# Re-ordering of Vector and Scalar engine work: norm statistics, and the hand-over into and first trips of the closing output-projection loop

A Trainium2 kernel in Tile, reviewed for correctness before it was run.

## The reference

~~~python
import jax, jax.numpy as jnp
from jax import lax
import numpy as np
D_MODEL = 1024
BATCH = 1
SEQ = 2048
DEPTH = 1
DEC_BATCH = 1
DEC_SEQ = 64
PAST_LEN = 4096
CHUNK = 64
QBLK = 128
SB_HEADS = 8
SB_HEAD_DIM = 128
SB_WIDTH = SB_HEADS * SB_HEAD_DIM
POOL_WINDOWS = (2, 4, 8, 16)
POOL_GROUPS = len(POOL_WINDOWS)
POOL_WIDTH = D_MODEL
POOL_GROUP_DIM = POOL_WIDTH // POOL_GROUPS
POOL_BUF = max(POOL_WINDOWS) - 1
IN_COLS = 4 * SB_WIDTH + 2 * POOL_WIDTH + 2 * D_MODEL
EPS = 1e-6
kernel_name = "stickbreak_pool_gated_hybrid_step"
def rmsnorm(x, g):
    xf = x.astype(jnp.float32)
    y = xf * lax.rsqrt(jnp.mean(xf * xf, axis=-1, keepdims=True) + EPS)
    return (y * g.astype(jnp.float32)).astype(x.dtype)
def split_proj(h, w_in):
    z = h @ w_in
    offs = np.cumsum([SB_WIDTH] * 4 + [POOL_WIDTH] * 2).tolist()
    q, k, v, ga, u, gb, mg = jnp.split(z, offs, axis=-1)
    b, t = h.shape[0], h.shape[1]
    hs = (b, t, SB_HEADS, SB_HEAD_DIM)
    return q.reshape(hs), k.reshape(hs), v.reshape(hs), ga, u, gb, mg
def stick_breaking(q, k, v, q_start):
    b, tq = q.shape[0], q.shape[1]
    tk = k.shape[1]
    z = jnp.einsum('bqhd,bkhd->bhqk', q, k,
                   preferred_element_type=jnp.float32) * (SB_HEAD_DIM ** -0.5)
    qpos = q_start + jnp.arange(tq)
    kpos = jnp.arange(tk)
    mask = kpos[None, :] < qpos[:, None]
    log_beta = jax.nn.log_sigmoid(z)
    log_1m = jnp.where(mask, log_beta - z, 0.0)
    after = lax.cumsum(log_1m, axis=3, reverse=True) - log_1m
    a = jnp.where(mask, jnp.exp(log_beta + after), 0.0)
    out = jnp.einsum('bhqk,bkhd->bqhd', a, v.astype(jnp.float32))
    return out.astype(q.dtype).reshape(b, tq, SB_WIDTH)
def multi_scale_pool(u, buf, pos_start, w_pool, pool_scale):
    b, t = u.shape[0], u.shape[1]
    ext = jnp.concatenate([buf.astype(u.dtype), u], axis=1).astype(jnp.float32)
    cs = jnp.cumsum(ext, axis=1)
    cs = jnp.concatenate([jnp.zeros_like(cs[:, :1]), cs], axis=1)
    pos = pos_start + jnp.arange(t)
    uf = u.astype(jnp.float32)
    outs = []
    for g, w in enumerate(POOL_WINDOWS):
        sl = slice(g * POOL_GROUP_DIM, (g + 1) * POOL_GROUP_DIM)
        hi = cs[:, POOL_BUF + 1:POOL_BUF + 1 + t, sl]
        lo = cs[:, POOL_BUF + 1 - w:POOL_BUF + 1 - w + t, sl]
        cnt = jnp.minimum(pos + 1, w).astype(jnp.float32)[None, :, None]
        outs.append((hi - lo) / cnt - uf[..., sl])
    p = jnp.concatenate(outs, axis=-1).astype(u.dtype)
    p = jnp.einsum('btgc,gcd->btgd', p.reshape(b, t, POOL_GROUPS, POOL_GROUP_DIM), w_pool)
    return p.reshape(b, t, POOL_WIDTH) * pool_scale
def merge_out(x, att, ga, pb, gb, mg, w_br_a, w_br_b, w_out):
    y_a = (att * jax.nn.silu(ga)) @ w_br_a
    y_b = (pb * jax.nn.silu(gb)) @ w_br_b
    gate = jax.nn.sigmoid(mg)
    m = gate[..., :D_MODEL] * y_a + gate[..., D_MODEL:] * y_b
    return x + m @ w_out
def setup_inputs(seed: int = 0) -> dict:
    key = jax.random.key(seed)
    ks = jax.random.split(key, 13)
    f = jnp.float32
    nrm = lambda k, s, sc: jax.random.normal(k, s, f) * sc
    return {
        "x_prompt": nrm(ks[0], (BATCH, SEQ, D_MODEL), 1.0),
        "x_sample": nrm(ks[1], (DEC_BATCH, DEC_SEQ, D_MODEL), 1.0),
        "cache_k": nrm(ks[2], (DEPTH, DEC_BATCH, PAST_LEN, SB_HEADS, SB_HEAD_DIM), 1.0),
        "cache_v": nrm(ks[3], (DEPTH, DEC_BATCH, PAST_LEN, SB_HEADS, SB_HEAD_DIM), 1.0),
        "state_pool": nrm(ks[4], (DEPTH, DEC_BATCH, POOL_BUF, POOL_WIDTH), 1.0),
        "norm_g": 1.0 + nrm(ks[5], (DEPTH, D_MODEL), 0.05),
        "w_in": nrm(ks[6], (DEPTH, D_MODEL, IN_COLS), D_MODEL ** -0.5),
        "w_pool": nrm(ks[7], (DEPTH, POOL_GROUPS, POOL_GROUP_DIM, POOL_GROUP_DIM), POOL_GROUP_DIM ** -0.5),
        "pool_scale": 1.0 + nrm(ks[8], (DEPTH, POOL_WIDTH), 0.1),
        "w_br_a": nrm(ks[9], (DEPTH, SB_WIDTH, D_MODEL), SB_WIDTH ** -0.5),
        "w_br_b": nrm(ks[10], (DEPTH, POOL_WIDTH, D_MODEL), POOL_WIDTH ** -0.5),
        "w_out": nrm(ks[11], (DEPTH, D_MODEL, D_MODEL), D_MODEL ** -0.5),
        "final_g": 1.0 + nrm(ks[12], (D_MODEL,), 0.05),
    }
def reference(x_prompt, x_sample, cache_k, cache_v, state_pool, norm_g, w_in, w_pool,
              pool_scale, w_br_a, w_br_b, w_out, final_g):
    xp, xs = x_prompt, x_sample
    past_len = cache_k.shape[2]
    kp_l, vp_l, pp_l, ks_l, vs_l, ps_l = [], [], [], [], [], []
    for l in range(DEPTH):
        h = rmsnorm(xp, norm_g[l])
        q, k, v, ga, u, gb, mg = split_proj(h, w_in[l])
        n_blk = xp.shape[1] // QBLK
        att = jnp.concatenate(
            [stick_breaking(q[:, i * QBLK:(i + 1) * QBLK], k[:, :(i + 1) * QBLK],
                            v[:, :(i + 1) * QBLK], i * QBLK) for i in range(n_blk)], axis=1)
        zero_buf = jnp.zeros((xp.shape[0], POOL_BUF, POOL_WIDTH), u.dtype)
        pb = multi_scale_pool(u, zero_buf, 0, w_pool[l], pool_scale[l])
        xp = merge_out(xp, att, ga, pb, gb, mg, w_br_a[l], w_br_b[l], w_out[l])
        kp_l.append(k)
        vp_l.append(v)
        pp_l.append(u[:, -POOL_BUF:])
        h = rmsnorm(xs, norm_g[l])
        q, k, v, ga, u, gb, mg = split_proj(h, w_in[l])
        k_all = jnp.concatenate([cache_k[l].astype(k.dtype), k], axis=1)
        v_all = jnp.concatenate([cache_v[l].astype(v.dtype), v], axis=1)
        att = stick_breaking(q, k_all, v_all, past_len)
        buf = state_pool[l].astype(u.dtype)
        pb = multi_scale_pool(u, buf, past_len, w_pool[l], pool_scale[l])
        xs = merge_out(xs, att, ga, pb, gb, mg, w_br_a[l], w_br_b[l], w_out[l])
        ks_l.append(k)
        vs_l.append(v)
        ps_l.append(jnp.concatenate([buf, u], axis=1)[:, -POOL_BUF:])
    y_prompt = rmsnorm(xp, final_g)
    y_sample = rmsnorm(xs, final_g)
    return (y_prompt, y_sample, jnp.stack(kp_l), jnp.stack(vp_l), jnp.stack(pp_l),
            jnp.stack(ks_l), jnp.stack(vs_l), jnp.stack(ps_l))
_drawn_inputs = setup_inputs
def setup_inputs(seed=0):
    import zlib
    import numpy as np
    out = dict(_drawn_inputs(seed))
    spreads = {}
    factors = {'cache_k': 5.235}
    for name, (base, spread) in spreads.items():
        noise = np.random.default_rng([zlib.crc32(name.encode()), seed]).standard_normal(out[name].shape)
        drawn = base * np.exp(spread * noise) if base else spread * noise
        out[name] = __import__('jax').numpy.asarray(drawn.astype(out[name].dtype))
    for name, factor in factors.items():
        out[name] = (out[name] * factor).astype(out[name].dtype)
    return out
~~~

## The kernel before

This version passed the check below.

Parts that the change does not touch are left out, as marked.

~~~python
from contextlib import ExitStack
import concourse.bass as bass
import concourse.tile as tile
from concourse import bass_utils, mybir
from concourse.masks import make_identity
from concourse._compat import with_exitstack
F32 = mybir.dt.float32
F32R = mybir.dt.float32r
AF = mybir.ActivationFunctionType
ALU = mybir.AluOpType
PSUM = bass.MemoryType.PSUM
DRAM = bass.MemoryType.DRAM
P = 128
D = 1024
KT = D // P
H = 8
DH = 128
SEQ = 2048
DEC = 64
PAST = 4096
RA = SEQ // 2 + DEC
RB = SEQ // 2
R = SEQ + DEC
WINDOWS = (2, 4, 8, 16)
BUF = 15
EPS = 1e-6
SCALE = DH ** -0.5
NEG = -1e30
OFF_Q, OFF_K, OFF_V, OFF_GA, OFF_U, OFF_GB, OFF_M = (i * 1024 for i in range(7))
GROUPS_A = ((0, 512), (512, 256), (768, 320))
GROUPS_B = ((0, 512), (512, 512))
FINE_A = ((0, 256), (256, 256), (512, 256), (768, 320))
FINE_B = ((0, 256), (256, 256), (512, 256), (768, 256))
NR = 352
WFORMS = ("b11", "b21", "t2", "t1", "t3", "b22", "t4")
# ... lines 36 to 42 left out
):
# ... lines 44 to 50 left out
    dram = ctx.enter_context(tc.tile_pool(name="dram", bufs=1, space=DRAM))
    aT_d = dram.tile([D, R], F32, name="aT_d")
    bT_d = dram.tile([D, R], F32, name="bT_d")
    gb_d = dram.tile([D, R], F32, name="gb_d")
    sm_d = dram.tile([2 * D, R], F32, name="sm_d")
    mp_d = dram.tile([D, R], F32, name="mp_d")
    m_d = dram.tile([D, R], F32, name="m_d")
    tw_d = dram.tile([3, 4, D // 2, D // 2], F32, name="tw_d")
    const = ctx.enter_context(tc.tile_pool(name="const", bufs=1))
    ident = const.tile([P, P], F32, name="ident")
    make_identity(nc, ident)
    identr = const.tile([P, P], F32R, name="identr")
    rstd = const.tile([P, 17], F32, name="rstd")
    def split(hi, lo, src, eng=None):
        if eng == "v":
            nc.vector.tensor_copy(hi, src)
        else:
            nc.scalar.copy(hi, src)
        (nc.gpsimd if eng == "g" else nc.vector).tensor_tensor(lo, src, hi.bitcast(F32), op=ALU.subtract)
    def rsqrt_of_mean(out, ss, tmp):
        v = tmp[0]
        nc.vector.tensor_scalar(v, ss, 1.0 / D, EPS, op0=ALU.mult, op1=ALU.add)
        nc.scalar.activation(tmp[1], v, AF.Sqrt)
        nc.vector.reciprocal(out, tmp[1])
        nc.vector.tensor_tensor(tmp[1], out, out, op=ALU.mult)
        nc.vector.tensor_tensor(tmp[1], tmp[1], v, op=ALU.mult)
        nc.vector.tensor_scalar(tmp[1], tmp[1], -0.5, 1.5, op0=ALU.mult, op1=ALU.add)
        nc.vector.tensor_tensor(out, out, tmp[1], op=ALU.mult)
    def row_tile(half, i):
        if half == 0 and i == 8:
            return xs, DEC
        r0 = half * 1024 + i * P
# ... lines 83 to 93 left out
    def run(*gens):
        gens = [[g, t, 0.0] for g, t in gens if g is not None]
        while gens:
            g = min(gens, key=lambda x: x[2] / x[1])
# ... lines 98 to 116 left out
    with ExitStack() as front:
        pool = front.enter_context(tc.tile_pool(name="front", bufs=1, side="left"))
        psum = front.enter_context(tc.tile_pool(name="fpsum", bufs=2, space=PSUM))
        sidex = ExitStack()
        side = sidex.enter_context(tc.tile_pool(name="side", bufs=1, side="right"))
        attx = ExitStack()
        attp = attx.enter_context(tc.tile_pool(name="attp", bufs=1, side="right"))
        def stage(name):
            return side.tile([P, 528], F32, name=name, tag="st", bufs=4)
        def outgoing(name):
            return pool.tile([P, 512], F32, name=name, tag="out", bufs=3)
        mask2 = side.tile([P, DEC], F32R, name="mask2")
        ident2 = side.tile([P, DEC], F32, name="ident2")
        pscale = side.tile([P, KT], F32, name="pscale")
        icnt = side.tile([P, 16], F32, name="icnt")
        hist = side.tile([P, KT, BUF], F32, name="hist")
        shist = side.tile([P, KT, BUF], F32, name="shist")
        ss = pool.tile([P, 17], F32, name="ss")
        sq = [pool.tile([P, 17], F32, name=f"sq{i}") for i in range(2)]
        nc.vector.memset(ss, 1.0)
        nc.scalar.activation(sq[0], ss, AF.Sqrt)
        hhi = pool.tile([P, KT, RA], F32R, name="hhi")
        hlo = pool.tile([P, KT, RA], F32R, name="hlo")
        def square_sum(c, b, m, xt):
            jk = attp.tile([P, 528], F32, name="jk", tag="be", bufs=8)
            acc = pool.tile([P, 1], F32, name="acc", tag="acc", bufs=4)
            nc.scalar.activation(jk[0:m, 0:512], xt[0:m, 0:512], AF.Square,
                                 accum_out=ss[0:m, c:c + 1] if b == 0 else acc[0:m])
            if b == 1:
                nc.vector.tensor_tensor(ss[0:m, c:c + 1], ss[0:m, c:c + 1], acc[0:m], op=ALU.add)
        def root(c0, n):
            rsqrt_of_mean(rstd[:, c0:c0 + n], ss[:, c0:c0 + n], [t[:, c0:c0 + n] for t in sq])
        def load_x(half, i, b, t):
            src, m = row_tile(half, i)
            nc.sync.dma_start(t[0:m, 0:512], src[:, b * 512:(b + 1) * 512])
            return m
        def norm_gain():
            g = []
            for b in range(2):
                g.append(attp.tile([P, 528], F32, name="g_bc", tag="be", bufs=8))
                nc.sync.dma_start(g[b][:, 0:512], norm_g[0:1, b * 512:(b + 1) * 512].broadcast_to([P, 512]))
            return g
        def normalise(half, i, b, m, xt, gain):
            c = half * 9 + i
            x = xt[0:m, 0:512]
            if b and c > 1:
                nc.vector.tensor_scalar(x, x, rstd[0:m, c:c + 1], None, op0=ALU.mult)
                nc.gpsimd.tensor_tensor(x, x, gain[b][0:m, 0:512], op=ALU.mult)
            else:
                nc.vector.scalar_tensor_tensor(x, x, rstd[0:m, c:c + 1], gain[b][0:m, 0:512],
                                               op0=ALU.mult, op1=ALU.mult)
        def transposed_h(i, b, m, xt):
            tr = psum.tile([P, 512], F32, name="tr")
# ... lines 170 to 177 left out
        def prepare_x0(i0, i1):
            for i in range(i0, i1):
                m = DEC if i == 8 else P
                if 4 <= i < 8:
                    both = attp.tile([P, 2, 512], F32, name="xt2", tag="v", bufs=4)
                for b in range(2):
                    if i < 4:
                        xt = attp.tile([P, 512], F32, name="xt", tag=("khi", "klo")[b], bufs=4)
# ... lines 186 to 191 left out
                    x0[i, b] = xt
            if not gain0:
                gain0.extend(norm_gain())
            root(i0, i1 - i0)
# ... lines 196 to 210 left out
        def build_h1(i0, i1):
            gain = norm_gain()
            for i in range(i0, i1):
                for b in range(2):
                    xt = attp.tile([P, 528], F32, name="xb", tag="be", bufs=8)
# ... lines 216 to 218 left out
        def load_w(src, kts, width, eng=None):
            whi = pool.tile([P, kts, width], F32R, name="whi", tag="whi", bufs=2)
            wlo = pool.tile([P, kts, width], F32R, name="wlo", tag="wlo", bufs=2)
            sv = src.rearrange("(k p) c -> p k c", p=P)
            step = 512 // width
            for k in range(0, kts, step):
                raw = pool.tile([P, step, width], F32, name="raw", tag="raw", bufs=3)
# ... lines 226 to 228 left out
        def proj(groups, slabs, eng=None):
            ws = [load_w(win[:, col:col + P], KT, P, eng) for col, _ in slabs]
            for g, (c0, n) in enumerate(groups):
                for (whi, wlo), (_, evac) in zip(ws, slabs):
                    ps = psum.tile([P, 512], F32, name="pj")
# ... lines 234 to 245 left out
        def gate_evac(half, dst, row, silu):
            def evac(g, c0, n, ps):
                s = outgoing("sgm")
                nc.scalar.activation(s[:, 0:n], ps[:, 0:n], AF.Sigmoid)
                if silu:
                    nc.vector.tensor_tensor(s[:, 0:n], ps[:, 0:n], s[:, 0:n], op=ALU.mult)
                r0 = half * RA + c0
                nc.sync.dma_start(dst[row:row + P, r0:r0 + n], s[:, 0:n])
# ... lines 254 to 258 left out
        def pool_group(half, gi):
# ... lines 260 to 262 left out
            wraw = pool.tile([P, 2, 256], F32, name="wraw", tag="raw", bufs=3)
            nc.sync.dma_start(wraw, w_pool[0, gi].rearrange("(k p) c -> p k c", p=P))
            wphi = side.tile([P, 2, 256], F32R, name="wphi")
            wplo = side.tile([P, 2, 256], F32R, name="wplo")
            split(wphi, wplo, wraw)
            def pooled(hi, lo, t0, n, ext, start):
                cur, width = ext, 1
                while width < w:
                    nxt = side.tile([P, 528], F32, name=f"s{2 * width}")
                    c0 = BUF - w + 2 * width
                    nc.vector.tensor_tensor(nxt[:, c0:BUF + n], cur[:, c0:BUF + n],
                                            cur[:, c0 - width:BUF + n - width], op=ALU.add)
                    cur, width = nxt, width * 2
                b0 = w if start else 0
                if start:
                    nc.vector.tensor_tensor(cur[:, BUF:BUF + w], cur[:, BUF:BUF + w], icnt[:, 0:w], op=ALU.mult)
                    nc.vector.tensor_tensor(cur[:, BUF:BUF + w], cur[:, BUF:BUF + w], ext[:, BUF:BUF + w],
                                            op=ALU.subtract)
                res = cur[:, BUF + b0:BUF + n]
                nc.vector.scalar_tensor_tensor(res, res, 1.0 / w, ext[:, BUF + b0:BUF + n],
                                               op0=ALU.mult, op1=ALU.subtract)
                split(hi[:, t0:t0 + n], lo[:, t0:t0 + n], cur[:, BUF:BUF + n])
            def evac_u(s):
                c = gi * 2 + s
                def evac(g, c0, n, ps):
                    hi = side.tile([P, 512], F32R, name="phi", tag="qhi", bufs=3)
                    lo = side.tile([P, 512], F32R, name="plo", tag="qlo", bufs=3)
                    parts[s, g] = (hi, lo)
                    ext = stage("ext")
                    last = g == len(groups) - 1
                    npr = min(n, 1024 - c0)
                    if g == 0 and half == 0:
                        nc.gpsimd.memset(ext[:, 0:BUF], 0.0)
                    else:
                        nc.vector.tensor_copy(ext[:, 0:BUF], hist[:, c, :])
                    nc.scalar.copy(ext[:, BUF:BUF + npr], ps[:, 0:npr])
                    nc.vector.tensor_copy(hist[:, c, :], ext[:, npr:npr + BUF])
                    if half == 1 and last:
                        defer(2500, lambda: tail_out(c, hist[:, c, :], pool_prompt))
                    if npr < n:
# ... lines 303 to 307 left out
                        pooled(hi, lo, npr, DEC, es, False)
                    pooled(hi, lo, 0, npr, ext, half == 0 and g == 0)
                    if s == 1:
                        for t in range(2):
                            row, r0 = (gi * 2 + t) * P, half * RA + c0
                            gates[t, g] = attp.tile([P, 528], F32, name="gbl", tag="be", bufs=8)
# ... lines 314 to 317 left out
            def mapped(g, c0, n, s):
                r0 = half * RA + c0
                c = gi * 2 + s
                pb = psum.tile([P, 512], F32, name="z")
# ... lines 322 to 328 left out
                nc.vector.scalar_tensor_tensor(bt[:, 0:n], pb[:, 0:n], pscale[:, c:c + 1], bt[:, 0:n],
                                               op0=ALU.mult, op1=ALU.mult)
                nc.sync.dma_start(bT_d[c * P:(c + 1) * P, r0:r0 + n], bt[:, 0:n])
                return 6 * mm_ns(n)
            yield from proj(groups, [(OFF_U + (gi * 2 + s) * P, evac_u(s)) for s in range(2)])
        def tail_out(c, src, dst):
            tr = psum.tile([P, 512], F32, name="tr")
            nc.tensor.transpose(tr[0:BUF, 0:P], src, ident)
            t = side.tile([P, P], F32, name="tl", tag="sgs", bufs=2)
# ... lines 338 to 340 left out
        def constants():
            nc.vector.tensor_copy(identr, ident)
            mtmp = side.tile([P, P], F32, name="mtmp", tag="sgs", bufs=2)
# ... lines 344 to 351 left out
        def load_state():
# ... lines 353 to 357 left out
            def turned():
                tr = psum.tile([P, 512], F32, name="tr")
# ... lines 360 to 367 left out
        sq_d = [dram.tile([P, DEC], F32, name=f"sq_d{i}") for i in range(H)]
        sg_d = [dram.tile([P, DEC], F32, name=f"sg_d{i}") for i in range(H)]
        sk_d = [dram.tile([P, DEC], F32, name=f"sk_d{i}") for i in range(H)]
        sv_d = [dram.tile([DEC, P], F32, name=f"sv_d{i}") for i in range(H)]
        def kchunk():
            return (attp.tile([P, 512], F32R, name="khi", tag="khi", bufs=4),
                    attp.tile([P, 512], F32R, name="klo", tag="klo", bufs=4))
        def vchunk():
            t = attp.tile([P, 2, 512], F32R, name="v", tag="v", bufs=4)
            return t[:, 0], t[:, 1]
        def natural(src, rows, dst):
            tr = psum.tile([P, 512], F32, name="tr")
# ... lines 380 to 389 left out
        def head_proj(half, hd, fine=False):
# ... lines 391 to 398 left out
            def spill(kind, c, o, src):
                if half == 0:
                    if o == 0:
                        kvd[kind, hd, c] = dram.tile([P, 512], F32, name=f"{kind}d{hd}_{c}")
                    n = src.shape[-1]
                    nc.sync.dma_start(kvd[kind, hd, c][:, o:o + n], src)
            def evac_k(g, c0, n, ps):
# ... lines 406 to 434 left out
            def evac_q(g, c0, n, ps):
                npr = min(n, 1024 - c0)
                blk, b0 = c0h + c0 // 512, c0 % 512
                if b0 == 0:
                    out["q"][blk] = (side.tile([P, 512], F32R, name="qhi", tag="qhi", bufs=3),
                                     side.tile([P, 512], F32R, name="qlo", tag="qlo", bufs=3))
                qhi, qlo = out["q"][blk]
                split(qhi[:, b0:b0 + npr], qlo[:, b0:b0 + npr], ps[:, 0:npr])
                if npr < n:
                    t = side.tile([P, P], F32, name="qsm", tag="sgs", bufs=2)
                    nc.scalar.copy(t[:, 0:DEC], ps[:, npr:n])
                    nc.sync.dma_start(sq_d[hd], t[:, 0:DEC])
            def evac_g(g, c0, n, ps):
                npr = min(n, 1024 - c0)
                blk, b0 = c0h + c0 // 512, c0 % 512
                if b0 == 0:
                    turn[0] += 1
                    out["g"][blk] = side.tile([P, 528], F32, name="sga", tag=f"s{2 << turn[0] % 4}")
                t = out["g"][blk][:, b0:b0 + npr]
                nc.scalar.activation(t, ps[:, 0:npr], AF.Sigmoid)
                nc.vector.tensor_tensor(t, ps[:, 0:npr], t, op=ALU.mult)
                if npr < n:
                    t = side.tile([P, P], F32, name="gsm", tag="sgs", bufs=2)
                    nc.scalar.activation(t[:, 0:DEC], ps[:, npr:n], AF.Sigmoid)
                    nc.vector.tensor_tensor(t[:, 0:DEC], ps[:, npr:n], t[:, 0:DEC], op=ALU.mult)
                    nc.sync.dma_start(sg_d[hd], t[:, 0:DEC])
            if fine:
# ... lines 462 to 471 left out
        def weights_of_block(z, off, carry, diag=False, be=None):
            if be is None:
                be = attp.tile([P, 528], F32, name="be", tag="be", bufs=8)
            om = attp.tile([P, 513], F32, name="om", tag="om", bufs=3)
            nc.scalar.activation(om[:, off:512], z[:, off:512], AF.Sigmoid, scale=-SCALE)
            nc.scalar.activation(be[:, off:512], z[:, off:512], AF.Sigmoid, scale=SCALE)
            if carry is None:
                nc.gpsimd.memset(om[:, 512:513], 1.0)
            else:
# ... lines 481 to 484 left out
            rev = om[:, off:513][:, ::-1]
            nc.vector.tensor_tensor_scan(rev, rev, rev, 1.0, op0=ALU.mult, op1=ALU.bypass)
            nxt = attp.tile([P, 1], F32, name="carry", tag="carry", bufs=10)
            nc.gpsimd.tensor_copy(nxt, om[:, off:off + 1])
            nc.vector.tensor_tensor(be[:, off:512], be[:, off:512], om[:, off + 1:513], op=ALU.mult)
            return be, nxt
        def split_weights():
            t = attp.tile([P, 2, 512], F32R, name="a", tag="a", bufs=2)
            return t[:, 0], t[:, 1]
        class Stream:
# ... lines 495 to 506 left out
            def scores(self, n):
# ... lines 508 to 510 left out
                for cc in range(2 * self.half - 1, -1, -1):
                    if cc in out["k"]:
                        continue
                    for kind, chunk in (("k", kchunk), ("v", vchunk)):
                        raw = attp.tile([P, 512], F32, name=f"{kind}back", tag=f"{kind}raw", bufs=2)
# ... lines 516 to 522 left out
                z = psum.tile([P, 512], F32, name="z")
# ... lines 524 to 530 left out
            def transposes(self, n):
                hd, qb, c, j = self.units[n]
                i0 = j if c == qb else 0
                tr = psum.tile([P, 512], F32, name="tr")
# ... lines 535 to 541 left out
            def products(self, n):
# ... lines 543 to 546 left out
                if first:
                    self.acc = psum.tile([P, 512], F32, name="att")
# ... lines 549 to 553 left out
                if last:
                    o = outgoing("ao")
                    nc.scalar.copy(o, self.acc)
                    nc.gpsimd.tensor_tensor(o, o, heads[self.half, hd]["g"][qb][:, 0:512], op=ALU.mult)
                    r0 = self.half * RA + (qb - 2 * self.half) * 512
                    nc.sync.dma_start(aT_d[hd * P:(hd + 1) * P, r0:r0 + 512], o)
                return 3 * mm_ns(512 - s.start)
            def steps(self, hd):
                end = len(self.units)
                while self.n < end + 5 and (hd is None or (self.n < end and self.units[self.n][0] == hd)):
                    n = self.n
                    self.n += 1
# ... lines 566 to 571 left out
        def sample_stream():
            units = [(hp, c) for hp in range(H // 2) for c in range(PAST // 512, -1, -1)]
            NEW = PAST // 512
            st = {}
            qs, gs, accs, carry = {}, {}, {}, {}
            def keys(n):
# ... lines 578 to 580 left out
                if c == NEW:
                    t = attp.tile([P, 2, 2, DEC], F32, name="sin", bufs=1)
# ... lines 583 to 585 left out
                    gs[hp] = attp.tile([P, 2, DEC], F32, name="sgin", bufs=2)
                    for hh in range(2):
                        nc.sync.dma_start(gs[hp][:, hh, :], sg_d[2 * hp + hh])
                    q2 = [attp.tile([P, 2, P], F32R, name=nm, bufs=1) for nm in ("q2", "q2h")]
# ... lines 590 to 601 left out
                for e in range(2):
                    raw = attp.tile([P, 2, 2 * P], F32, name="kraw", bufs=2)
# ... lines 604 to 606 left out
                for hh in range(2):
                    tr = psum.tile([P, 512], F32, name="tr")
# ... lines 609 to 614 left out
            def scores(n):
# ... lines 616 to 622 left out
                be = attp.tile([P, 528], F32, name="be", tag="be", bufs=8)
                for hh in range(2):
                    khi, klo = ks[hh]
                    z = psum.tile([P, 512], F32, name="z")
                    nc.tensor.matmul(z[:, off:512], q2[:, hh, :], khi[:, 0:m], start=True, stop=False)
                    nc.tensor.matmul(z[:, off:512], q2h[:, hh, :], klo[:, 0:m], start=False, stop=not new)
                    if new:
                        nc.tensor.matmul(z[:, off:512], identr, mask2, start=False, stop=True)
                    own = slice(hh * DEC, (hh + 1) * DEC)
                    nc.scalar.copy(be[own, off:512], z[P - DEC - hh * DEC:P - hh * DEC, off:512])
                    nc.vector.tensor_tensor(be[own, off:512], z[own, off:512], be[own, off:512], op=ALU.add)
                be, carry[0] = weights_of_block(be, off, None if new else carry[0], be=be)
                vs = []
                for e in range(1 if new else 2):
                    raw = attp.tile([P, 2, 2 * P], F32, name="vraw", bufs=2)
                    v = attp.tile([P, 2, 2, 2, P], F32R, name="v2", tag="v", bufs=4)
# ... lines 639 to 650 left out
            def transposes(n):
# ... lines 652 to 655 left out
                tr = psum.tile([P, 512], F32, name="tr")
                for j in range(nt):
                    nc.tensor.transpose(tr[0:m, j * P:(j + 1) * P], be[:, off + j * m:off + (j + 1) * m], ident)
                a = attp.tile([P, 4, 2, 2, DEC], F32R, name="a2", tag="a", bufs=2)
# ... lines 660 to 663 left out
            def products(n):
                hp, c = units[n]
                a, vs, m, nt = st.pop(n)
                if c == NEW:
                    accs[0] = psum.tile([P, 512], F32, name="att")
                acc = accs[0]
                for j in range(nt):
                    for hh in range(2):
                        nc.tensor.matmul(acc[:, hh * 256:(hh + 1) * 256],
                                         a[0:m, j, hh].rearrange("p s q -> p (s q)"),
                                         vs[j // 2][0:m, j % 2, hh].rearrange("p s d -> p (s d)"),
                                         start=c == NEW and hh == 0, stop=c == 0 and j == nt - 1 and hh == 1)
                if c == 0:
                    parts = []
                    for hh in range(2):
                        o = side.tile([P, P], F32, name="as", tag="sgs", bufs=2)
                        nc.scalar.copy(o, acc[:, hh * 256:hh * 256 + P])
                        nc.vector.tensor_tensor(o, acc[:, hh * 256 + P:(hh + 1) * 256], o, op=ALU.add)
                        parts.append(o)
                    def done():
                        tr = psum.tile([P, 512], F32, name="tr")
# ... lines 685 to 687 left out
                        nc.vector.tensor_tensor(o2[:, 0:P], tr[:, 0:P], gs[hp].rearrange("p h q -> p (h q)"),
                                                op=ALU.mult)
                        for hh in range(2):
                            k = 2 * hp + hh
# ... lines 692 to 705 left out
        SAMPLE_NS = 32 * 3070.0 + 4 * 1500.0
        def heads_phase(half, first):
# ... lines 708 to 710 left out
            for hd in range(H - 1):
                run((att.steps(hd), att.head_ns(hd)), (head_proj(half, hd + 1), pns),
                    (stats1(), 8.0) if half == 0 and hd == 2 else (None, 0))
                if half == 0 and hd == 2:
                    load_state()
            settle(True)
            return chain(att.steps(H - 1), att.steps(None)), att.head_ns(H - 1) + 6000.0
        fine_ns = 2 * 24 * mm_ns(256)
        first = head_proj(0, 0, True)
# ... lines 720 to 756 left out
        wright = ctx.enter_context(tc.tile_pool(name="wright", bufs=1, side="right"))
        rform = ctx.enter_context(tc.tile_pool(name="rform", bufs=1, side="right"))
        wpool = {nm: wright for nm in WFORMS[:4]}
        weights = (w_br_a[0], w_br_b[0], w_out[0])
        def kept_tile(name):
            return rform.tile([P, 2, NR], F32, name=name, tag="kept", bufs=4)
# ... lines 763 to 775 left out
        def sums_step(i, k):
            t = {}
            for h in range(2):
                r = h * 512 + k * P
                raw = wright.tile([P, 2, 512], F32, name="wraw", bufs=2)
# ... lines 781 to 791 left out
        def form_half(i, nm, k, pin=False):
# ... lines 793 to 797 left out
            raw = wright.tile([P, 2, 512], F32, name="wraw", bufs=2)
            pinned(nc.sync.dma_start(raw, src[k * P:(k + 2) * P].rearrange("(k p) c -> p k c", p=P)), pin)
            def halves():
                if k == 0:
                    wf[i, nm] = [wpool[nm].tile([P, 4, 512], F32R, name=f"{nm}{part}") for part in ("hi", "lo")]
# ... lines 803 to 815 left out
        def row_form():
            return [rform.tile([P, 4, NR], F32R, name=nm, bufs=2) for nm in ("rhi", "rlo")]
        wf, rf = {}, {}
        def before_closing():
            yield from weight_sums(0)
            yield from weight_sums(1)
            for p in range(2):
                hi, lo = rf[p] = row_form()
                for k in (0, 2):
                    raw = wright.tile([P, 2, 512], F32, name="wraw", bufs=2)
# ... lines 826 to 833 left out
    wleft = ctx.enter_context(tc.tile_pool(name="wleft", bufs=1, side="left"))
    wpool.update((nm, wleft) for nm in WFORMS[4:])
    def product(ps, stat, mov, first, cols, rows):
        for k in range(4):
            nc.tensor.matmul(ps, stat[0][:, k, cols], mov[0][:, k, rows], start=first and k == 0, stop=False,
                             skip_group_check=True)
            nc.tensor.matmul(ps, stat[0][:, k, cols], mov[1][:, k, rows], start=False, stop=False,
# ... lines 841 to 843 left out
    E = mybir.EngineType
    bpsum = ctx.enter_context(tc.tile_pool(name="bpsum", bufs=2, space=PSUM))
    ahead = {}
    def kept(ps, name):
        t = kept_tile(name)
        if len(ps.shape) == 2:
            t = t.rearrange("p a b -> p (a b)")[0:ps.shape[0], 0:ps.shape[1]]
        nc.scalar.copy(t, ps)
        return t
    pairs = [(half * RA + i * P, half * 1024 + i * P) for half in range(2) for i in range(0, 8, 2)]
    merged, of, s34 = {}, {}, {}
    def fetch(n):
        r0 = pairs[n][0]
        merged[n] = [pool.tile([P, 4, 256], F32, name=nm) for nm in ("mt", "mb")]
        for h in range(2):
            nc.sync.dma_start(merged[n][h], m_d[h * 512:(h + 1) * 512, r0:r0 + 256].rearrange("(k p) r -> p k r", p=P))
    def residual(src, m):
        xt = pool.tile([P, D], F32, name="xo", bufs=4)
# ... lines 862 to 878 left out
    def sum_tile(name):
        t = gates.tile([P, 2, NR], F32, name=name, tag="mp", bufs=3)
        return t.rearrange("p a b -> p (a b)")[:, 0:512].rearrange("p (k c) -> p k c", k=4)
    def out_b(n):
        r11, r12, r21, r22 = blocks(n)
        s1, s2 = sum_tile("s1"), sum_tile("s2")
        s34[n] = [kept_tile(nm).rearrange("p a b -> p (a b)")[:, 0:512].rearrange("p (k c) -> p k c", k=4)
                  for nm in ("s3", "s4")]
        nc.vector.tensor_tensor(s1, r21, r22, op=ALU.add)
        nc.vector.tensor_tensor(s2, s1, r11, op=ALU.subtract)
        group(n, ("s2", "s1"), (s2, s1))
        nc.vector.tensor_tensor(s34[n][0], r11, r21, op=ALU.subtract)
        nc.vector.tensor_tensor(s34[n][1], r12, s2, op=ALU.subtract)
    def out_c(n):
        group(n, ("s3", "s4"), s34.pop(n))
    def out_d(n):
        t = wright.tile([P, 2, 512], F32R, name="a22", tag="wraw", bufs=2)
        of[n, "a22"] = [t[:, j].rearrange("p (k c) -> p k c", k=4) for j in range(2)]
        split(*of[n, "a22"], blocks(n)[3])
    with tc.manual_schedule(engines={E.PE, E.DVE, E.Activation, E.SP}):
        gates = ctx.enter_context(tc.tile_pool(name="gates", bufs=1, side="left"))
        rowx = ExitStack()
        rowp = rowx.enter_context(tc.tile_pool(name="rowp", bufs=1, side="left"))
# ... lines 902 to 905 left out
        def load_rows(s, nm):
# ... lines 907 to 909 left out
            raws[nm] = rowp.tile([P, 4, NR], F32, name=nm)
            r0 = (2 * t + a) * NR
            nc.sync.dma_start(raws[nm], src[b * 512:(b + 1) * 512, r0:r0 + NR].rearrange("(k p) r -> p k r", p=P))
        def sum3():
            raws["s3"] = rowp.tile([P, 4, NR], F32, name="s3")
            nc.vector.tensor_tensor(raws["s3"], raws["r11"], raws["r21"], op=ALU.subtract)
        def sum12():
            nc.vector.tensor_tensor(raws["r21"], raws["r21"], raws["r22"], op=ALU.add)
            nc.vector.tensor_tensor(raws["r11"], raws["r21"], raws["r11"], op=ALU.subtract)
        def sum4():
# ... lines 920 to 927 left out
        def load_gate(n):
            if n < len(leave):
                i, c, rs = where(n)
                sgs_[n] = gates.tile([P, 2, NR], F32, name="sg", bufs=5)
                r0 = i * D + c * P
                nc.sync.dma_start(sgs_[n], sm_d[r0:r0 + 2 * P, rs].rearrange("(j p) r -> p j r", p=P))
        def load_other(n):
            if n < len(leave) and leave[n][0]:
                i, c, rs = where(n)
                mps[n] = gates.tile([P, 2, NR], F32, name="mp", bufs=3)
                nc.sync.dma_start(mps[n], mp_d[c * P:(c + 2) * P, rs].rearrange("(j p) r -> p j r", p=P))
        count = [0]
        def emit(src, other, hold=False):
# ... lines 941 to 943 left out
            sg = sgs_.pop(n)
            if other is not None:
                nc.vector.tensor_tensor(other, src, other, op=ALU.add)
                src = other
            nc.vector.tensor_tensor(sg, src, sg, op=ALU.mult)
            def leaves():
                if i:
                    nc.vector.tensor_tensor(sg, sg, mps.pop(n), op=ALU.add)
                nc.gpsimd.dma_start((mp_d, m_d)[i][c * P:(c + 2) * P, rs].rearrange("(j p) r -> p j r", p=P), sg)
                load_other(n + 2)
# ... lines 954 to 958 left out
        for i, base, nms, at in ((0, 2, WFORMS[4:], [5, 6, 7, 8, 9, 10]),
# ... lines 960 to 962 left out
            for h in at:
                when.setdefault(h, []).append(None)
        sums_at = {11 + 4 * k: k for k in range(4)}
        def weights_at(h):
            if h - 2 in sums_at:
                pending.pop()()
            for w in when.get(h, ()):
                if w is not None:
                    wnext[0] = forms(*w)
                next(wnext[0])
            if h in sums_at:
                pending.append(sums_step(2, sums_at[h]))
        pending = []
        wnext = [None]
        for nm in ("r21", "r11", "r22"):
            load_rows(0, nm)
# ... lines 979 to 983 left out
        for s, (i, t, p) in enumerate(order):
            r = rf.pop(s)
            more = s - p + 7 < len(order)
            for cc in range(2):
                if p == 0:
                    xs_[cc] = bpsum.tile([P, 2, 512], F32, name="x")
                elif p in (1, 3):
                    ys_[cc] = bpsum.tile([P, 2, 512], F32, name="y")
                acc = (xs_ if p in (0, 2, 4, 6) else ys_)[cc]
                for j in range(2):
                    c = 2 * cc + j
                    product(acc[:, j, 0:NR], wf[i, WFORMS[p]], r, p in (0, 1, 3),
                            slice(c * P, (c + 1) * P), slice(0, NR))
                out = acc[:, :, 0:NR]
                if p == 0:
                    x1[cc] = kept(out, "x1")
# ... lines 1000 to 1009 left out
                elif s + 1 < len(order):
                    emit(out, None)
                elif cc == 0:
                    held = emit(out, None, True)
                    out_a(0)
                else:
                    tail = emit(out, None, True)
                    held()
                    out_b(0)
                    tail()
                if cc == 1:
                    make(s + 2)
                    if p == 0:
                        sum4()
                    if more and p == 5:
                        sum3()
                    if more and p == 6:
                        sum12()
                if not more and (p, cc) == (4, 1):
                    rowx.close()
                    pool = ctx.enter_context(tc.tile_pool(name="back", bufs=1, side="left"))
                    fetch(0)
                weights_at(2 * s + cc)
                if more and (p, cc) in ((2, 0), (3, 0), (5, 0), (5, 1)):
                    load_rows(s + 7 - p, {2: "r11", 3: "r21", 5: ("r12", "r22")[cc]}[p])
                if not more and (p, cc) == (5, 1):
                    xts = residuals(0)
        left, right, whole, cols = slice(0, 512), slice(512, 1024), slice(0, 512), slice(0, P)
        g_bc = []
        done = []
        def norm_sums(i):
            xt, m, _ = done[i]
            for b in range(2):
                jk = pool.tile([P, 512], F32, name="bjk")
                nc.scalar.activation(jk[0:m], xt[0:m, b * 512:(b + 1) * 512], AF.Square,
                                     accum_out=acc[b][0:m, i:i + 1])
        def norm_root(n=2, m=P):
            nc.vector.tensor_tensor(acc[0][0:m, 0:n], acc[0][0:m, 0:n], acc[1][0:m, 0:n], op=ALU.add)
            nc.vector.tensor_scalar(acc[2][0:m, 0:n], acc[0][0:m, 0:n], 1.0 / D, EPS, op0=ALU.mult, op1=ALU.add)
            nc.scalar.activation(acc[3][0:m, 0:n], acc[2][0:m, 0:n], AF.Sqrt)
        def norm_scale(n=2, m=P):
            v, tmp, out = (acc[j][0:m, 0:n] for j in (2, 3, 4))
            nc.vector.reciprocal(out, tmp)
            nc.vector.tensor_tensor(tmp, out, out, op=ALU.mult)
            nc.vector.tensor_tensor(tmp, tmp, v, op=ALU.mult)
            nc.vector.tensor_scalar(tmp, tmp, -0.5, 1.5, op0=ALU.mult, op1=ALU.add)
            nc.vector.tensor_tensor(out, out, tmp, op=ALU.mult)
            for i in range(n):
                xt, m, dst = done[i]
                for b in range(2):
                    bs = slice(b * 512, (b + 1) * 512)
                    nc.vector.scalar_tensor_tensor(xt[0:m, bs], xt[0:m, bs], acc[4][0:m, i:i + 1], g_bc[b][0:m],
                                                   op0=ALU.mult, op1=ALU.mult)
                    nc.gpsimd.dma_start(dst[:, bs], xt[0:m, bs])
        def join(xt, bs, ps, other):
            if other is None:
                nc.vector.tensor_tensor(xt[:, bs], ps, xt[:, bs], op=ALU.add)
                return
            nc.vector.tensor_tensor(other, ps, other, op=ALU.add)
            if n:
                nc.vector.tensor_tensor(xt[:, bs], xt[:, bs], other, op=ALU.add)
            else:
                late.append((xt, bs, other))
        def add_late():
            while late:
                xt, bs, other = late.pop(0)
                nc.vector.tensor_tensor(xt[:, bs], xt[:, bs], other, op=ALU.add)
        late = []
        def accumulator(nm):
            return bpsum.tile([P, 2, 512], F32, name=nm)[:, 0]
        for n, (_, r) in enumerate(pairs):
            wo = {nm: wf.get((2, nm)) for nm in WFORMS}
            f = {nm: of.pop((n, nm)) for nm in ("a11", "a12", "s2", "s1")}
            last = n + 1 == len(pairs)
            x = accumulator("x")
            product(x, f["a11"], wo["b11"], True, cols, whole)
            x1 = kept(x, "x1")
            if n:
                norm_sums(1)
            else:
                weights_at(85)
# ... lines 1091 to 1098 left out
            f.update((nm, of.pop((n, nm))) for nm in ("s3", "s4"))
            if not last:
                fetch(n + 1)
            else:
                tail = [pool.tile([P, 4, 256], F32, name=nm) for nm in ("mt", "mb")]
                for h in range(2):
                    src = m_d[h * 512:(h + 1) * 512, 1024:RA].rearrange("(k p) r -> p k r", p=P)
                    nc.sync.dma_start(tail[h][:, :, 0:DEC], src)
            product(x, f["s2"], wo["t2"], False, cols, whole)
            x2 = kept(x, "x2")
            if n:
# ... lines 1110 to 1112 left out
            y = accumulator("y")
            product(y, f["s1"], wo["t1"], True, cols, whole)
            x5 = kept(y, "x5")
            if n == 0:
                weights_at(88)
                out_d(0)
                wo["t4"] = wf[2, "t4"]
                acc = [pool.tile([P, 2], F32, name=f"acc{i}") for i in range(5)]
                for b in range(2):
                    t = gates.tile([P, 2, NR], F32, name="fg_bc", tag="sg", bufs=5)
                    g_bc.append(t.rearrange("p a b -> p (a b)")[:, 0:512])
                    nc.sync.dma_start(g_bc[b], final_g.rearrange("(a d) -> a d", a=1)[:, b * 512:(b + 1) * 512].broadcast_to([P, 512]))
            if n and not last:
                out_a(n + 1)
            if last:
                both = row_form()
                for h in range(2):
# ... lines 1130 to 1132 left out
            join(xts[1], right, x, x5)
            nxt = residuals(n + 1) if not last else [residual(xs, DEC)]
            product(y, f["s4"], wf[2, "b22"], False, cols, whole)
            join(xts[0], right, y, x2)
            if n == 0:
                out_a(1)
            add_late()
            done = [(xts[i], P, yp[r + i * P:r + (i + 1) * P]) for i in range(2)]
            if not last:
                out_b(n + 1)
            product(x, of.pop((n, "a22")), wo["t4"], False, cols, whole)
            norm_sums(0)
            join(xts[1], left, x, None)
            if not last:
                out_d(n + 1)
            xts = nxt
        xt = xts[0]
        norm_sums(1)
        norm_root()
        for b, terms in enumerate((((0, "b11"), (1, "b21")), ((0, "b11"), (0, "t1"), (1, "b22")))):
# ... lines 1153 to 1165 left out
            t = kept(ps[DEC:P], "low")
            nc.vector.tensor_tensor(xt[0:DEC, bs], t, xt[0:DEC, bs], op=ALU.add)
            nc.vector.tensor_tensor(xt[0:DEC, bs], ps[0:DEC], xt[0:DEC, bs], op=ALU.add)
        norm_sums(0)
        norm_root(1, DEC)
        norm_scale(1, DEC)
_INS = ['x_prompt', 'x_sample', 'cache_k', 'cache_v', 'state_pool', 'norm_g', 'w_in', 'w_pool',
        'pool_scale', 'w_br_a', 'w_br_b', 'w_out', 'final_g']
_OUTS = [((1, SEQ, D), 'float32'), ((1, DEC, D), 'float32'),
         ((1, 1, SEQ, H, DH), 'float32'), ((1, 1, SEQ, H, DH), 'float32'), ((1, 1, BUF, D), 'float32'),
         ((1, 1, DEC, H, DH), 'float32'), ((1, 1, DEC, H, DH), 'float32'), ((1, 1, BUF, D), 'float32')]
def kernel(**inputs):
# ... lines 1178 to 1184 left out
    for name in _INS:
        a = _np.ascontiguousarray(inputs[name])
        arrays[f"in_{name}_dram"] = a
        args.append(nc.dram_tensor(f"in_{name}_dram", a.shape, _mybir.dt.from_np(a.dtype), kind="ExternalInput").ap())
    for i, (shape, dtype) in enumerate(_OUTS):
        dt = _mybir.dt.from_np(_np.dtype(dtype))
        args.append(nc.dram_tensor(f"out_{i}_dram", shape, dt, kind="ExternalOutput").ap())
# ... lines 1192 to 1197 left out
~~~

## The change

The change shortens the Vector engine's critical stretches. The reciprocal-root refinement and the row sums are rewritten as fused `scalar_tensor_tensor` steps with a small constant tile `eps`, and all first-half rows are normalised in one fused Vector instruction instead of sharing the work with GpSimd. In the closing phase, operand sums that the tensor engine waits for (`out_b`) are issued ahead of work that can wait: the first sum, `s1`, ahead of `held()`, and all of them ahead of the late residual adds of the first row pair. The first pair's square sums and the second pair's `a22` split move into the start of trip 1 to match.

~~~diff
--- before.py
+++ after.py
@@ -60,23 +60,25 @@
     ident = const.tile([P, P], F32, name="ident")
     make_identity(nc, ident)
     identr = const.tile([P, P], F32R, name="identr")
     rstd = const.tile([P, 17], F32, name="rstd")
+    eps = const.tile([P, 8], F32, name="eps")
+    nc.vector.memset(eps, EPS)
     def split(hi, lo, src, eng=None):
         if eng == "v":
             nc.vector.tensor_copy(hi, src)
         else:
             nc.scalar.copy(hi, src)
         (nc.gpsimd if eng == "g" else nc.vector).tensor_tensor(lo, src, hi.bitcast(F32), op=ALU.subtract)
     def rsqrt_of_mean(out, ss, tmp):
         v = tmp[0]
-        nc.vector.tensor_scalar(v, ss, 1.0 / D, EPS, op0=ALU.mult, op1=ALU.add)
+        stt = nc.vector.scalar_tensor_tensor
+        stt(v, ss, 1.0 / D, eps[:, 0:ss.shape[1]], op0=ALU.mult, op1=ALU.add)
         nc.scalar.activation(tmp[1], v, AF.Sqrt)
         nc.vector.reciprocal(out, tmp[1])
-        nc.vector.tensor_tensor(tmp[1], out, out, op=ALU.mult)
-        nc.vector.tensor_tensor(tmp[1], tmp[1], v, op=ALU.mult)
-        nc.vector.tensor_scalar(tmp[1], tmp[1], -0.5, 1.5, op0=ALU.mult, op1=ALU.add)
-        nc.vector.tensor_tensor(out, out, tmp[1], op=ALU.mult)
+        stt(tmp[1], out, -0.5, out, op0=ALU.mult, op1=ALU.mult)
+        stt(tmp[1], tmp[1], 1.0, v, op0=ALU.mult, op1=ALU.mult)
+        stt(out, tmp[1], 1.5, out, op0=ALU.add, op1=ALU.mult)
     def row_tile(half, i):
         if half == 0 and i == 8:
             return xs, DEC
         r0 = half * 1024 + i * P
@@ -142,9 +144,10 @@
             acc = pool.tile([P, 1], F32, name="acc", tag="acc", bufs=4)
             nc.scalar.activation(jk[0:m, 0:512], xt[0:m, 0:512], AF.Square,
                                  accum_out=ss[0:m, c:c + 1] if b == 0 else acc[0:m])
             if b == 1:
-                nc.vector.tensor_tensor(ss[0:m, c:c + 1], ss[0:m, c:c + 1], acc[0:m], op=ALU.add)
+                nc.vector.scalar_tensor_tensor(ss[0:m, c:c + 1], ss[0:m, c:c + 1], 1.0, acc[0:m],
+                                               op0=ALU.mult, op1=ALU.add)
         def root(c0, n):
             rsqrt_of_mean(rstd[:, c0:c0 + n], ss[:, c0:c0 + n], [t[:, c0:c0 + n] for t in sq])
         def load_x(half, i, b, t):
             src, m = row_tile(half, i)
@@ -158,9 +161,9 @@
             return g
         def normalise(half, i, b, m, xt, gain):
             c = half * 9 + i
             x = xt[0:m, 0:512]
-            if b and c > 1:
+            if b and c > 8:
                 nc.vector.tensor_scalar(x, x, rstd[0:m, c:c + 1], None, op0=ALU.mult)
                 nc.gpsimd.tensor_tensor(x, x, gain[b][0:m, 0:512], op=ALU.mult)
             else:
                 nc.vector.scalar_tensor_tensor(x, x, rstd[0:m, c:c + 1], gain[b][0:m, 0:512],
@@ -878,14 +881,17 @@
         group(n, ("a11", "a12"), (r11, r12))
     def sum_tile(name):
         t = gates.tile([P, 2, NR], F32, name=name, tag="mp", bufs=3)
         return t.rearrange("p a b -> p (a b)")[:, 0:512].rearrange("p (k c) -> p k c", k=4)
-    def out_b(n):
+    def out_b(n, held=None):
         r11, r12, r21, r22 = blocks(n)
-        s1, s2 = sum_tile("s1"), sum_tile("s2")
+        s1 = sum_tile("s1")
         s34[n] = [kept_tile(nm).rearrange("p a b -> p (a b)")[:, 0:512].rearrange("p (k c) -> p k c", k=4)
                   for nm in ("s3", "s4")]
         nc.vector.tensor_tensor(s1, r21, r22, op=ALU.add)
+        if held:
+            held()
+        s2 = sum_tile("s2")
         nc.vector.tensor_tensor(s2, s1, r11, op=ALU.subtract)
         group(n, ("s2", "s1"), (s2, s1))
         nc.vector.tensor_tensor(s34[n][0], r11, r21, op=ALU.subtract)
         nc.vector.tensor_tensor(s34[n][1], r12, s2, op=ALU.subtract)
@@ -1013,10 +1019,9 @@
                     held = emit(out, None, True)
                     out_a(0)
                 else:
                     tail = emit(out, None, True)
-                    held()
-                    out_b(0)
+                    out_b(0, held)
                     tail()
                 if cc == 1:
                     make(s + 2)
                     if p == 0:
@@ -1083,8 +1088,11 @@
             last = n + 1 == len(pairs)
             x = accumulator("x")
             product(x, f["a11"], wo["b11"], True, cols, whole)
             x1 = kept(x, "x1")
+            if n == 1:
+                norm_sums(0)
+                out_d(1)
             if n:
                 norm_sums(1)
             else:
                 weights_at(85)
@@ -1135,16 +1143,17 @@
             product(y, f["s4"], wf[2, "b22"], False, cols, whole)
             join(xts[0], right, y, x2)
             if n == 0:
                 out_a(1)
-            add_late()
             done = [(xts[i], P, yp[r + i * P:r + (i + 1) * P]) for i in range(2)]
             if not last:
                 out_b(n + 1)
+            add_late()
             product(x, of.pop((n, "a22")), wo["t4"], False, cols, whole)
-            norm_sums(0)
+            if n:
+                norm_sums(0)
             join(xts[1], left, x, None)
-            if not last:
+            if n and not last:
                 out_d(n + 1)
             xts = nxt
         xt = xts[0]
         norm_sums(1)
~~~

## The check

The check is the build for the chip, then a run in the instruction-level simulator with its race detector on. The run must end, and the outputs must be finite and agree with the reference within bounds. The ways it can end:

A. it passes
B. a data race: two accesses to the same memory (SBUF, PSUM or DRAM) that nothing orders, a PSUM bank conflict among them
C. a semaphore race: a wait that different increments can meet, or an increment or clear that is not ordered with a wait and can change what the wait sees
D. deadlock or hang: instructions wait on each other for ever, whether the build finds the cycle, the simulator stops, or the run times out
E. NaN or inf turns up in an output or on the way
F. wrong values: finite, but they differ from the reference by more than the check allows
G. a read of memory that was never written or still holds another tile's data, or an access out of bounds
H. the build refuses the kernel: no space, an operand or instruction that the hardware rules do not allow, or a check of the builder such as low-precision accumulation
I. the chip stops the program with an error

## The review, before the run

**Norm arithmetic.** `stt(v, ss, 1.0 / D, eps…)` gives ss/D + EPS. The next three steps give -0.5·y², times v, then (t + 1.5)·y. This is the same Newton step as before, and the operand order matches existing uses such as `scalar_tensor_tensor(res, res, 1.0 / w, ext…)`. `eps` is written by the memset before any use. Its 8 columns cover the 8 second-half rows. The old `c > 1` test suggests a first piece of two rows, leaving at most 7 of the first nine. One root call, `root(i0, i1 - i0)`, is shown, but the values of `i0` and `i1` are hidden, and so is the call for the second half, so a small doubt stays.

**SBUF space.** Summing the visible front, side, attention and const tiles gives about 212.4 kB of about 212,800 usable bytes. `eps` adds 32 bytes. This is tight but fits on what is shown.

**`normalise`.** The first half now always takes the existing fused branch. The product is the same and no new buffer is used.

**`out_b(0, held)`, tag "mp", 3 slots.** Before the last two emits leave, two `mps` tiles are live. `s1` takes the third slot. `held()` then reads and releases one, and `s2` is first written after it. The order fits three slots, and `tail()` still follows. `fetch(0)` reads early rows, which `held` does not write.

**`norm_sums(0)` and `out_d(1)` in trip 1.** `done` still names trip 0's tiles and `acc` exists by then. `out_d(1)` precedes `fetch(2)`, so `mt`/`mb` are read before they are replaced. `of[1, "a22"]` is set before its pop. Later trips still get `out_d(n + 1)` at the end of the previous trip. The "wraw" tag has two slots, and trip 0's `a22` is released by its last product.

**`add_late()` after `out_b(n + 1)`, tag "kept", 4 slots.** This place deserves the least trust. In trip 0, `join` does not finish the residual add. It writes `other` and does `late.append((xt, bs, other))`, so each kept tile stays live until `add_late` reads it.

- `x5` is held by `join(xts[1], right, x, x5)`.
- `x2` is held by `join(xts[0], right, y, x2)`.
- `x1` is copied out because `x` goes on accumulating. Its only use in this scheme is the first output block (a11·b11 + a12·b21), joined in the left-out lines, so it too should be in `late`.

That makes three live tiles when `out_b(1)` starts. `s3` and `s4` of pair 0 are gone, because `out_c(0)` must have run before `f.update` pops their splits. One slot is free.

`out_b(1)` then writes two more tiles of the tag:
- `s34[n][0]` = r11 − r21 takes the fourth slot.
- `s34[n][1]` = r12 − s2 is the fifth tile for four slots.

A slot comes back only when `add_late` reads `x1`, `x5` or `x2` with `nc.vector.tensor_tensor(xt[:, bs], xt[:, bs], other…)`. Those reads are on the Vector engine and now come after the `s4` write. The loop lies inside `tc.manual_schedule(engines={E.PE, E.DVE, …})`, so the Vector engine cannot take them first. The write waits for the release, and the release waits behind the write. The old order flushed `late` first, leaving only two kept tiles needed during `out_b(1)`.

This closes only if a left-out line flushes `x1` earlier. Then 2 + 2 = 4 would just fit. An early flush would defeat the purpose of `late`, and no visible line does it. Trips n ≥ 1 are safe because `join` adds at once and `late` is empty.

**Races and values.** Semaphores are generated by Tile. No new unsynchronised access or changed formula was found, and the order of additions into `xt` is the same.

A 17%, B 1%, C 1%, D 72%, E 1%, F 1%, G 1%, H 6%, I 0%.

Forecast: D.

## The result

The version deadlocked.

~~~text
DeadlockException: Deadlock detected!
Tile s4_27327 (needed by I-27338, InstTensorTensor from kernel.py::897) is waiting for a slot of tag 'kept' of pool 'rform' (bufs=4); all of that tag's slots are held by s3_27326, x1_27206, x2_27254, x5_27273.
Tile mb_27406 (needed by I-27408, InstDMACopy from kernel.py::862) is waiting for a slot of tag 'mb' (without tag= or offset=, a tile's tag is its name) of pool 'back' (bufs=1); all of that tag's slots are held by mb_27239.
If the tiles on a line above must be live at the same time, raise bufs= for their tag or give some of them another tag.
  line 1201, in kernel: with _tile.TileContext(nc) as tc:
~~~

## The repair

A later version passed the same check. Against the failing version:

~~~diff
--- before.py
+++ after.py
@@ -876,29 +876,31 @@
         for j, (nm, src) in enumerate(zip(names, srcs)):
             split(hi[:, j], lo[:, j], src)
             of[n, nm] = (hi[:, j], lo[:, j])
     def out_a(n):
         r11, r12, r21, r22 = blocks(n)
         group(n, ("a11", "a12"), (r11, r12))
     def sum_tile(name):
         t = gates.tile([P, 2, NR], F32, name=name, tag="mp", bufs=3)
         return t.rearrange("p a b -> p (a b)")[:, 0:512].rearrange("p (k c) -> p k c", k=4)
-    def out_b(n, held=None):
+    def out_b(n, held=None, then=None):
         r11, r12, r21, r22 = blocks(n)
         s1 = sum_tile("s1")
-        s34[n] = [kept_tile(nm).rearrange("p a b -> p (a b)")[:, 0:512].rearrange("p (k c) -> p k c", k=4)
-                  for nm in ("s3", "s4")]
         nc.vector.tensor_tensor(s1, r21, r22, op=ALU.add)
         if held:
             held()
         s2 = sum_tile("s2")
         nc.vector.tensor_tensor(s2, s1, r11, op=ALU.subtract)
         group(n, ("s2", "s1"), (s2, s1))
+        if then:
+            then()
+        s34[n] = [kept_tile(nm).rearrange("p a b -> p (a b)")[:, 0:512].rearrange("p (k c) -> p k c", k=4)
+                  for nm in ("s3", "s4")]
         nc.vector.tensor_tensor(s34[n][0], r11, r21, op=ALU.subtract)
         nc.vector.tensor_tensor(s34[n][1], r12, s2, op=ALU.subtract)
     def out_c(n):
         group(n, ("s3", "s4"), s34.pop(n))
     def out_d(n):
         t = wright.tile([P, 2, 512], F32R, name="a22", tag="wraw", bufs=2)
         of[n, "a22"] = [t[:, j].rearrange("p (k c) -> p k c", k=4) for j in range(2)]
         split(*of[n, "a22"], blocks(n)[3])
     with tc.manual_schedule(engines={E.PE, E.DVE, E.Activation, E.SP}):
@@ -1140,20 +1142,19 @@
             product(x, f["s3"], wo["t3"], False, cols, whole)
             join(xts[1], right, x, x5)
             nxt = residuals(n + 1) if not last else [residual(xs, DEC)]
             product(y, f["s4"], wf[2, "b22"], False, cols, whole)
             join(xts[0], right, y, x2)
             if n == 0:
                 out_a(1)
             done = [(xts[i], P, yp[r + i * P:r + (i + 1) * P]) for i in range(2)]
             if not last:
-                out_b(n + 1)
-            add_late()
+                out_b(n + 1, then=add_late)
             product(x, of.pop((n, "a22")), wo["t4"], False, cols, whole)
             if n:
                 norm_sums(0)
             join(xts[1], left, x, None)
             if n and not last:
                 out_d(n + 1)
             xts = nxt
         xt = xts[0]
         norm_sums(1)
~~~

## Which parts matter

Each of these was run through the same check:

- the repair without its part at lines 1149 to 1150 (from `out_b(n + 1)`) of the failing version: deadlocked, as before

## Why

**The fault.** In trip 0 of the closing loop, `add_late()` was moved from before `out_b(n + 1)` to after it. In that trip `join` does not finish the residual add where `other` is given. It runs `late.append((xt, bs, other))`, so each tile in `late` stays live until `add_late` reads it with `nc.vector.tensor_tensor(xt[:, bs], xt[:, bs], other, op=ALU.add)`.

**The slot count.** All these tiles come from `kept_tile`, whose tag has four slots: `tag="kept", bufs=4`. When `out_b(1)` starts, x1, x2 and x5 are live, which makes three. Inside it, `nc.vector.tensor_tensor(s34[n][0], r11, r21, op=ALU.subtract)` writes s3 into the fourth slot. The next line, `nc.vector.tensor_tensor(s34[n][1], r12, s2, op=ALU.subtract)`, needs a fifth.

The tool shows the same set: `s4_27327` waits and the slots "are held by s3_27326, x1_27206, x2_27254, x5_27273". Its kernel.py::897 is the s4 line, counted from the failing version's line number in the first hunk header of the repair's diff.

**The cycle.** In code order the holders x1, x2 and x5 come first, then s3, then the waiting s4 write, and only then the reads in `add_late` that would free x1, x2 and x5.

The s4 write and the `add_late` reads are both Vector instructions. The loop stands inside `tc.manual_schedule(engines={E.PE, E.DVE, E.Activation, E.SP})`, which lists that engine, so the reads do not overtake the write. The write waits for the reads, and the reads stand behind the write.

**The second line of the message.** The tag "mb" is first written by `fetch(0)`, then by `fetch(1)` in trip 0 and `fetch(2)` in trip 1. The number of `mb_27239` falls between x1_27206 and x2_27254, which is where `fetch(n + 1)` stands between the two `kept` calls, so it is pair 1's tile. `mb_27406` is then pair 2's, waiting for pair 1's last reads. Those include `out_d(1)` in trip 1, behind the stuck write. This wait is a consequence. Raising `bufs` of "mb" would leave the first line of the message as it is.

**The repair.** `out_b(n + 1, then=add_late)` with `if then: then()` puts the three reads after the s1/s2 operands have been split and before s3 and s4 are written. The three old tiles can then go, and the two new ones fit in four slots. This is a cure: slot counts are unchanged and the cycle is gone, while s1 and s2 still go ahead of the late adds.

The run of parts confirms it. Without the change at lines 1149 to 1150, the repair "deadlocked, as before". In that run the move of the `s34[n] = [kept_tile(nm)…` list was still present, so the move alone does not help. A tile takes its slot at its first write, not at the call, so the move is probably not needed at all. The repair without it was not run.

Putting `add_late()` back ahead of `out_b(n + 1)` should also remove the cycle, at the cost of the intended order (not run in this version). Raising `bufs` to 5 was not run either.

The rest of the first change was kept in the passing version and is no part of the cycle over `kept`: `eps`, the fused norm steps, `c > 8`, `out_b(0, held)`, the moved `norm_sums(0)` and `out_d(1)`.

**Not settled.** The line that joins x1 is left out above. The tool shows that x1 was held, and the repair shows that draining `late` suffices. The body of `blocks` is left out too, so it is inference that `out_d(1)` reads mb. That the read of x1 stands in `add_late` is inference too.

## On a chip

The builder raised the exception at `with _tile.TileContext(nc) as tc:`, so no program reached a chip. A program that kept this order with four slots would hold a wait that its own engine's later instructions must satisfy; the Trainium skill's page "Debugging Trainium Hangs" names unsatisfiable dependencies or waits as a cause of hangs. That a chip would hang here is inference from the code and that page, not a run.

## The review in hindsight

The review was right in both letter and place. The deciding step was to treat the entries of `late` as live tiles and count them against `bufs=4`: "`s34[n][1]` = r12 − s2 is the fifth tile for four slots". It then asked which engine frees a slot and found it to be the same engine, in fixed order. The tool named the same waiter and the same four holders.

It inferred that x1 was in `late` from left-out lines and said so. It also gave a condition that would have saved the version, 2 + 2 = 4. The tool's list shows x1 still held, which closed that doubt.

One point could not be settled from the page. The SBUF total, "about 212.4 kB", was summed from visible tiles only, as the review said, while lines that may allocate more are left out. It could not show that `eps` fits; the later version's pass does.

The review did not foresee the second waiter, `mb_27406`. It noted that `out_d(1)` reads pair 1's blocks before `fetch(2)` replaces them, which is one link by which that transfer waits as well.

## What to carry to other kernels

When a change moves deferred reads behind new work, list every tile that the deferral keeps live and add the tiles of the same tag that are now first written before the reads and are still live then. If the sum exceeds `bufs` and the write and the freeing reads sit on one engine whose order is fixed, expect the build to deadlock. Moving the `tile()` call does not help, because the slot is taken at the first write; with `bufs` and tags unchanged, enough of the freeing reads must come before that write. In a report with several waiters, look for one whose release depends on no other listed waiter, if there is one, and treat the others as possible consequences.
